# A change to a kernel

A Trainium2 kernel in Tile. Each change is traced through the code before it is run; then its result is given, and at the end why.

## The reference

~~~python
import math
import jax, jax.numpy as jnp
from jax import lax
import numpy as np
D_MODEL = 1024
BATCH = 1
SEQ = 2048
DEPTH = 1
CHUNK = 64
Q_BLOCK = 128
SB_HEADS = 16
SB_HEAD_DIM = 64
SB_WIDTH = SB_HEADS * SB_HEAD_DIM
CV_WIDTH = D_MODEL
CV_KERNEL = 31
LN_EPS = 1e-5
DEEPNORM_ALPHA = (2.0 * DEPTH) ** 0.25
DEEPNORM_BETA = (8.0 * DEPTH) ** -0.25
SPLIT_SIZES = (SB_WIDTH, SB_WIDTH, SB_WIDTH, SB_WIDTH, CV_WIDTH, CV_WIDTH, CV_WIDTH, D_MODEL, D_MODEL)
IN_WIDTH = sum(SPLIT_SIZES)
SPLIT_POINTS = tuple(int(i) for i in np.cumsum(SPLIT_SIZES)[:-1])
kernel_name = "stickbreak_conformer_gated_hybrid"
def _layer_norm(x, g, b):
    xf = x.astype(jnp.float32)
    mu = jnp.mean(xf, axis=-1, keepdims=True)
    var = jnp.mean(jnp.square(xf - mu), axis=-1, keepdims=True)
    y = (xf - mu) * lax.rsqrt(var + LN_EPS) * g.astype(jnp.float32) + b.astype(jnp.float32)
    return y.astype(x.dtype)
def _stick_breaking_attention(q, k, v):
    seq = q.shape[1]
    scale = 1.0 / math.sqrt(q.shape[-1])
    qf = q.astype(jnp.float32) * scale
    kf = k.astype(jnp.float32)
    vf = v.astype(jnp.float32)
    outs = []
    for start in range(0, seq, Q_BLOCK):
        end = start + Q_BLOCK
        logits = jnp.einsum('bqhd,bkhd->bhqk', qf[:, start:end], kf[:, :end])
        t_idx = start + jnp.arange(Q_BLOCK)[:, None]
        s_idx = jnp.arange(end)[None, :]
        mask = s_idx < t_idx
        log_not_beta = jnp.where(mask, jax.nn.log_sigmoid(-logits), 0.0)
        later = lax.cumsum(log_not_beta, axis=3, reverse=True) - log_not_beta
        weights = jnp.where(mask, jnp.exp(jax.nn.log_sigmoid(logits) + later), 0.0)
        outs.append(jnp.einsum('bhqk,bkhd->bqhd', weights, vf[:, :end]))
    return jnp.concatenate(outs, axis=1).astype(q.dtype)
def _causal_depthwise_conv(u, w, b):
    kw = w.shape[0]
    y = lax.conv_general_dilated(
        u, w[:, None, :].astype(u.dtype), window_strides=(1,), padding=[(kw - 1, 0)],
        dimension_numbers=('NWC', 'WIO', 'NWC'), feature_group_count=u.shape[-1])
    return y + b.astype(u.dtype)
def _hybrid_layer(x, w_in, w_sb_proj, conv_w, conv_b, conv_ln_g, conv_ln_b,
                  w_cv_proj, w_out, ln_g, ln_b):
    bsz, seq, _ = x.shape
    h = x @ w_in
    q, k, v, z_sb, c_val, c_gate, z_cv, g_sb, g_cv = jnp.split(h, SPLIT_POINTS, axis=-1)
    to_heads = lambda t: t.reshape(bsz, seq, SB_HEADS, SB_HEAD_DIM)
    o_sb = _stick_breaking_attention(to_heads(q), to_heads(k), to_heads(v)).reshape(bsz, seq, SB_WIDTH)
    y_sb = (o_sb * jax.nn.silu(z_sb)) @ w_sb_proj
    u = c_val * jax.nn.sigmoid(c_gate)
    u = _causal_depthwise_conv(u, conv_w, conv_b)
    u = jax.nn.silu(_layer_norm(u, conv_ln_g, conv_ln_b))
    y_cv = (u * jax.nn.silu(z_cv)) @ w_cv_proj
    merged = jax.nn.sigmoid(g_sb) * y_sb + jax.nn.sigmoid(g_cv) * y_cv
    return _layer_norm(DEEPNORM_ALPHA * x + merged @ w_out, ln_g, ln_b)
def setup_inputs(seed: int = 0) -> dict:
    key = jax.random.key(seed)
    ks = jax.random.split(key, 14)
    n = lambda kk, shape: jax.random.normal(kk, shape, dtype=jnp.float32)
    x = n(ks[0], (BATCH, SEQ, D_MODEL))
    ln_in_g = 1.0 + 0.02 * n(ks[1], (D_MODEL,))
    ln_in_b = 0.02 * n(ks[2], (D_MODEL,))
    w_in = n(ks[3], (DEPTH, D_MODEL, IN_WIDTH)) * D_MODEL ** -0.5
    w_sb_proj = n(ks[4], (DEPTH, SB_WIDTH, D_MODEL)) * (SB_WIDTH ** -0.5) * DEEPNORM_BETA
    conv_w = n(ks[5], (DEPTH, CV_KERNEL, CV_WIDTH)) * CV_KERNEL ** -0.5
    conv_b = 0.02 * n(ks[6], (DEPTH, CV_WIDTH))
    conv_ln_g = 1.0 + 0.02 * n(ks[7], (DEPTH, CV_WIDTH))
    conv_ln_b = 0.02 * n(ks[8], (DEPTH, CV_WIDTH))
    w_cv_proj = n(ks[9], (DEPTH, CV_WIDTH, D_MODEL)) * (CV_WIDTH ** -0.5) * DEEPNORM_BETA
    w_out = n(ks[10], (DEPTH, D_MODEL, D_MODEL)) * (D_MODEL ** -0.5) * DEEPNORM_BETA
    ln_post_g = 1.0 + 0.02 * n(ks[11], (DEPTH, D_MODEL))
    ln_post_b = 0.02 * n(ks[12], (DEPTH, D_MODEL))
    return {"x": x, "ln_in_g": ln_in_g, "ln_in_b": ln_in_b, "w_in": w_in,
            "w_sb_proj": w_sb_proj, "conv_w": conv_w, "conv_b": conv_b,
            "conv_ln_g": conv_ln_g, "conv_ln_b": conv_ln_b, "w_cv_proj": w_cv_proj,
            "w_out": w_out, "ln_post_g": ln_post_g, "ln_post_b": ln_post_b}
def reference(x, ln_in_g, ln_in_b, w_in, w_sb_proj, conv_w, conv_b, conv_ln_g, conv_ln_b,
              w_cv_proj, w_out, ln_post_g, ln_post_b):
    h = _layer_norm(x, ln_in_g, ln_in_b)
    for l in range(DEPTH):
        h = _hybrid_layer(h, w_in[l], w_sb_proj[l], conv_w[l], conv_b[l], conv_ln_g[l],
                          conv_ln_b[l], w_cv_proj[l], w_out[l], ln_post_g[l], ln_post_b[l])
    return h
_first_inputs = setup_inputs
def setup_inputs(seed=0):
    import zlib
    import numpy as np
    out = dict(_first_inputs(seed))
    spreads = {}
    factors = {'ln_in_b': 2.759,
     'conv_b': 8.0,
     'conv_ln_g': 8.0,
     'conv_ln_b': 8.0,
     'ln_post_g': 2.829,
     'ln_post_b': 2.887}
    for name, (base, spread) in spreads.items():
        noise = np.random.default_rng([zlib.crc32(name.encode()), seed]).standard_normal(out[name].shape)
        drawn = base * np.exp(spread * noise) if base else spread * noise
        out[name] = __import__('jax').numpy.asarray(drawn.astype(out[name].dtype))
    for name, factor in factors.items():
        out[name] = (out[name] * factor).astype(out[name].dtype)
    return out
_narrow_inputs = setup_inputs
def setup_inputs(seed=0):
    out = dict(_narrow_inputs(seed))
    wider = {'conv_ln_g': 6.74, 'conv_ln_b': 7.01, 'ln_post_g': 3.18, 'ln_post_b': 3.18}
    for name, times in wider.items():
        mean = out[name].mean()
        out[name] = (mean + times * (out[name] - mean)).astype(out[name].dtype)
    return out
_drawn_inputs = setup_inputs
def setup_inputs(seed=0):
    import zlib
    import numpy as np
    out = dict(_drawn_inputs(seed))
    spreads = {}
    factors = {}
    for name, (base, spread) in spreads.items():
        noise = np.random.default_rng([zlib.crc32(name.encode()), seed]).standard_normal(out[name].shape)
        drawn = base * np.exp(spread * noise) if base else spread * noise
        out[name] = __import__('jax').numpy.asarray(drawn.astype(out[name].dtype))
    for name, factor in factors.items():
        out[name] = (out[name] * factor).astype(out[name].dtype)
    return out
~~~

## The kernel

This version passes the check below.

~~~python
from contextlib import ExitStack
import concourse.bass as bass
import concourse.tile as tile
from concourse import mybir
from concourse.masks import make_identity
from concourse._compat import with_exitstack
F32 = mybir.dt.float32
F32R = mybir.dt.float32r
AF = mybir.ActivationFunctionType
ALU = mybir.AluOpType
P = 128
S = 2048
D = 1024
KB = D // P
CH = 512
NCH = S // CH
HALF = 1024
NPAIR = 8
KW = 31
EPS = 1e-5
ALPHA = 2.0 ** 0.25
QS = 0.125
LOW = 10_000_000
NBW = 4
LEAD = 5.0
LAG = 3
I0 = 1
PACE = 0.8
NQ = 4
R0 = 17
R1 = 3
QW = 256
COL_Q, COL_K, COL_V, COL_Z, COL_CV, COL_CG, COL_ZC, COL_GS, COL_GC = [i * D for i in range(9)]
@with_exitstack
def layer_kernel(ctx: ExitStack, tc, x, w_in, w_sb, w_cv, w_out, vecs, cw, rows, out):
    nc = tc.nc
    PS = bass.MemoryType.PSUM
    ctx.enter_context(tc.manual_schedule(engines={mybir.EngineType.PE}))
    const = ctx.enter_context(tc.tile_pool(name="const", bufs=1))
    ident = const.tile([P, P], F32, name="ident")
    make_identity(nc, ident)
    ones = const.tile([P, P], F32, name="ones")
    nc.gpsimd.memset(ones, 1.0 / D)
    vec = const.tile([P, 5, KB], F32, name="vec")
    nc.sync.dma_start(out=vec, in_=vecs)
    g_in, b_in, c_b, c_g, c_lb = (vec[:, i, :] for i in range(5))
    cwt = const.tile([P, KB, KW], F32, name="cwt")
    nc.sync.dma_start(out=cwt, in_=cw)
    csum = const.tile([P, KB, (KW + 1) // 2], F32, name="csum")
    nc.vector.tensor_copy(out=csum, in_=cwt[:, :, KW - 1::-2])
    nc.vector.tensor_tensor(out=csum[:, :, :KW // 2], in0=csum[:, :, :KW // 2], in1=cwt[:, :, KW - 2::-2], op=ALU.add)
    mhalf = const.tile([P, 1], F32, name="mhalf")
    nc.gpsimd.memset(mhalf, -0.5)
    mrs = const.tile([P, S // P, 2], F32, name="mrs")
    def dram(shape, dt, name):
        return tc.dram_tile(shape, dt, name=name)
    def dma(dst, src):
        nc.sync.dma_start(out=dst.bitcast(F32) if dst.dtype == F32R else dst,
                          in_=src.bitcast(F32) if src.dtype == F32R else src)
    CM = [(c, m) for c in range(NCH) for m in range(KB)]
    asb = {(c, m): dram([P, CH], F32, f"asb{c}_{m}") for c, m in CM}
    acv = {(c, m): dram([P, CH], F32, f"acv{c}_{m}") for c, m in CM}
    mdr = {(c, m): dram([P, CH], F32, f"mdr{c}_{m}") for c, m in CM}
    pdr = {(c, m): dram([P, CH], F32, f"pdr{c}_{m}") for c, m in CM}
    qdr = {(c, m): dram([2, P, CH], F32R, f"qdr{c}_{m}") for c, m in CM}
    kdr = {(c, m): dram([2, P, CH], F32R, f"kdr{c}_{m}") for c, m in CM}
    vdr = {(c, m, a): dram([P, 4, P], F32R, f"vdr{c}_{m}_{a}") for c, m in CM for a in (0, 1)}
    gat = {(c, m, e): dram([P, CH], F32, f"gat{c}_{m}{e}") for c, m in CM for e in ("s", "c", "z", "b", "u")}
    mud = {c: dram([P, CH], F32, f"mud{c}") for c in range(NCH)}
    xdr = {(c, e): dram([P, KB, CH], F32R, f"xdr{c}_{e}") for c in (2, 3) for e in (0, 1)}
    ydr = {(h, m): dram([P, 2, HALF // 2], F32, f"ydr{h}_{m}") for h in (0, 1) for m in range(KB)}
    ydq = {(h, m): dram([P, 2, HALF // 2], F32, f"ydq{h}_{m}") for h in (0, 1) for m in range(KB)}
    def split(src, hi, lo):
        nc.scalar.activation(hi, src, AF.Copy)
        nc.vector.tensor_tensor(out=lo, in0=src, in1=hi.bitcast(F32), op=ALU.subtract)
    def rsqrt_eps(dst, var, n):
        nc.gpsimd.tensor_scalar(out=dst, in0=var, scalar1=EPS, scalar2=None, op0=ALU.add)
        nc.gpsimd.tensor_tensor(out=dst, in0=dst, in1=mhalf.to_broadcast([P, n]), op=ALU.pow)
    xa = ctx.enter_context(tc.tile_pool(name="xa", bufs=2))
    wp = ctx.enter_context(tc.tile_pool(name="wp", bufs=2))
    sg_p = ctx.enter_context(tc.tile_pool(name="sg", bufs=2))
    cv_p = ctx.enter_context(tc.tile_pool(name="cv", bufs=1))
    sm = ctx.enter_context(tc.tile_pool(name="sm", bufs=4))
    mm_p = ctx.enter_context(tc.tile_pool(name="mmp", bufs=2, space=PS))
    tp_p = ctx.enter_context(tc.tile_pool(name="tpp", bufs=2, space=PS))
    def st(dt=F32):
        return sg_p.tile([P, CH], dt, name="st", tag="st", bufs=7)
    def tpt():
        return tp_p.tile([P, CH], F32, name="tp")
    def load_w(src, col):
        hi = wp.tile([P, KB, P], F32R, name="whi", bufs=2)
        lo = wp.tile([P, KB, P], F32R, name="wlo", bufs=2)
        for g in range(2):
            ks = slice(g * 4, g * 4 + 4)
            raw = wp.tile([P, 4, P], F32, name="wraw", bufs=2)
            nc.sync.dma_start(out=raw, in_=src[col // P][:, ks])
            split(raw, hi[:, ks], lo[:, ks])
        return hi, lo
    class Fill:
        def __init__(self):
            self.pieces = []
            self.blocks = []
            self.later = []
        def add(self, cost, fn):
            self.pieces.append((cost, fn))
            for e in self.later:
                e[0] -= 1
            due = [e[1] for e in self.later if e[0] <= 0]
            self.later = [e for e in self.later if e[0] > 0]
            self.pieces += due
        def delay(self, n, cost, fn):
            self.later.append([n, (cost, fn)])
        def weights(self, n):
            if n < len(self.blocks) and "w" not in self.blocks[n]:
                self.blocks[n]["w"] = load_w(*self.blocks[n]["src"])
        def parts(self, src, col, xs, use):
            b = {"src": (src, col)}
            me = len(self.blocks)
            self.blocks.append(b)
            def chunk(c, acts):
                box = {}
                def piece(g):
                    if g == 0:
                        self.weights(me)
                        box["ps"] = mm_p.tile([P, CH], F32, name="mm")
                    wh, wl = b["w"]
                    xh, xl = acts()
                    for kb in (2 * g, 2 * g + 1):
                        for n, (l, r) in enumerate(((wh, xh), (wh, xl), (wl, xh))):
                            nc.tensor.matmul(box["ps"], lhsT=l[:, kb], rhs=r[kb], start=(kb == 0 and n == 0),
                                             stop=(kb == KB - 1 and n == 2))
                    if g == 3:
                        with tc.high_priority(offset=500):
                            use(c, box["ps"])
                return [(1.3, lambda g=g: piece(g)) for g in range(4)]
            return [chunk(c, acts) for c, acts in xs], (0, lambda: self.weights(me + 1))
        def extend(self, pieces):
            for p_ in pieces:
                self.add(*p_)
        def soon(self, items, first=1, every=1):
            for k, p_ in enumerate(items):
                self.delay(first + every * k, *p_)
        def block(self, src, col, xs, use, after=None):
            chunks, nxt = self.parts(src, col, xs, use)
            for n, ((c, _), p_) in enumerate(zip(xs, chunks)):
                for g, piece in enumerate(p_):
                    self.add(*piece)
                    if n == 0 and g == 1:
                        self.add(*nxt)
                if after:
                    after(self, c)
        def pair(self, one, two, first=(), freed=((), ())):
            (a, na), (b, nb) = self.parts(*one), self.parts(*two)
            first = list(first)
            if first:
                self.extend(first[:4])
                for g in range(4):
                    self.extend([a[0][g], b[0][g]] + first[4 + 2 * g:6 + 2 * g])
                    if g == 0:
                        self.add(*na)
                for g in range(4):
                    self.extend([a[1][g]] + first[12 + 2 * g:14 + 2 * g])
            else:
                self.extend(a[0][:2] + [na] + a[0][2:])
                self.extend(b[0][:1])
                self.soon(freed[0])
                self.extend(b[0][1:])
                self.extend(a[1])
            self.extend(b[1][:1] + [nb])
            self.soon(freed[1])
            self.extend(b[1][1:])
    xt = {}
    def half(h):
        return (2 * h + 1, 2 * h)
    def xs(h):
        return [(c, lambda c=c: xt[c]) for c in half(h)]
    def prep(c):
        rows_ = []
        def load(j):
            rb = c * 4 + j
            bs = sm.tile([P, 2, 6], F32, name="bs")
            xr = [kv.tile([P, CH], F32, name="xr", tag="k2" if j < 2 else "v2", bufs=8) for _ in range(2)]
            for q in range(2):
                nc.sync.dma_start(out=xr[q], in_=x[rb * P:(rb + 1) * P, q * CH:(q + 1) * CH])
                nc.vector.bn_stats(out=bs[:, q], in_=xr[q])
            nc.vector.bn_aggr(out=mrs[:, rb], in_=bs)
            rsqrt_eps(mrs[:, rb, 1:2], mrs[:, rb, 1:2], 1)
            for q in range(2):
                nc.vector.tensor_scalar(out=xr[q], in0=xr[q], scalar1=mrs[:, rb, 0:1], scalar2=mrs[:, rb, 1:2],
                                        op0=ALU.subtract, op1=ALU.mult)
            rows_.append(xr)
        def turn(kb):
            xh, xl = xa_tile(xt, c)
            tp = tpt()
            for j in range(4):
                nc.tensor.transpose(out=tp[:, j * P:(j + 1) * P],
                                    in_=rows_[j][kb // 4][:, kb % 4 * P:(kb % 4 + 1) * P], identity=ident)
            f = st()
            nc.scalar.activation(f, tp, AF.Identity, scale=g_in[:, kb:kb + 1], bias=b_in[:, kb:kb + 1])
            split(f, xh, xl)
            if c >= 2:
                dma(xdr[c, 0][:, kb], xh)
                dma(xdr[c, 1][:, kb], xl)
        return [(0, lambda j=j: load(j)) for j in range(4)], [(0.44, lambda kb=kb: turn(kb)) for kb in range(KB)]
    def xa_tile(to, key):
        t = [xa.tile([P, CH], F32R, name=n, bufs=2 * KB) for n in ("xh", "xl")]
        hi, lo = to.setdefault(key, ([], []))
        hi.append(t[0])
        lo.append(t[1])
        return t
    def reprep(c):
        def load(kb):
            if kb == 0:
                xt.pop(c)
            for e, t in enumerate(xa_tile(xt, c)):
                dma(t, xdr[c, e][:, kb])
        return [(0, lambda kb=kb: load(kb)) for kb in range(KB)]
    def use_qk(dr, i):
        def use(c, ps):
            hi, lo = st(F32R), st(F32R)
            split(ps, hi, lo)
            dma(dr[c, i][0], hi)
            dma(dr[c, i][1], lo)
        return use
    def block_v(F, i, h):
        vs = {}
        def use(c, ps):
            vs[c] = st()
            nc.scalar.activation(vs[c], ps, AF.Copy)
        def turn(c):
            tp = tpt()
            for j in range(4):
                nc.tensor.transpose(out=tp[:, j * P:(j + 1) * P], in_=vs[c][:, j * P:(j + 1) * P], identity=ident)
            for a in range(2):
                t = st(F32R)
                tv = t.rearrange("p (b e d) -> p b e d", b=4, e=2)
                split(tp.rearrange("p (b e d) -> p b e d", b=4, e=2)[:, :, a], tv[:, :, a], tv[:, :, 1 - a])
                dma(vdr[c, i, a], tv.rearrange("p b e d -> p b (e d)"))
        F.block(w_in, COL_V + i * P, xs(h), use, after=lambda F, c: F.delay(3, 0.44, lambda: turn(c)))
    def silu_to(i, e):
        def use(c, ps):
            s = st()
            nc.scalar.activation(s, ps, AF.Sigmoid)
            nc.vector.tensor_tensor(out=s, in0=ps, in1=s, op=ALU.mult)
            dma(gat[c, i, e], s)
        return use
    def sig_to(i, e):
        def use(c, ps):
            s = st()
            nc.scalar.activation(s, ps, AF.Sigmoid)
            dma(gat[c, i, e], s)
        return use
    def even_odd(t):
        return t.rearrange("p (e n) -> p n e", e=2)
    def block_u(F, m, h):
        sg = {}
        def use_g(c, ps):
            sg[c] = sg_p.tile([P, CH], F32, name="gt", bufs=2)
            nc.scalar.activation(sg[c], ps, AF.Sigmoid)
        def use_v(c, ps):
            u = st()
            nc.vector.tensor_tensor(out=even_odd(u), in0=ps, in1=sg[c], op=ALU.mult)
            dma(gat[c, m, "u"], u)
            if c == 2 * h:
                slow.extend(conv(m, h))
        F.block(w_in, COL_CG + m * P, xs(h), use_g)
        F.block(w_in, COL_CV + m * P, xs(h), use_v)
    H0, H1 = (KW + 1) // 2, KW // 2
    ysum = {}
    HN = HALF // 2
    def conv(m, h):
        n = HN + H1
        def load():
            u = cv_p.tile([P, 2, HN + H0], F32, name="cu")
            for q in range(2):
                dma(u[:, :, q * 256:(q + 1) * 256], gat[2 * h + q, m, "u"].rearrange("p (e n) -> p e n", e=2))
            if h == 1:
                nc.gpsimd.memset(u[:, :, HN:HN + H1], 0.0)
            else:
                dma(u[:, :, HN:HN + H1], gat[2, m, "u"].rearrange("p (e n) -> p e n", e=2)[:, :, :H1])
            return u
        def run():
            u = load()
            for _ in range(4):
                yield
            d0 = cv_p.tile([P, n], F32, name="cd")
            y = cv_p.tile([P, 2, HN], F32, name="cy")
            u0, u1, y0, y1 = u[:, 0], u[:, 1], y[:, 0], y[:, 1]
            nc.vector.tensor_scalar(out=y1, in0=u1[:, :HN], scalar1=csum[:, m, 0:1], scalar2=c_b[:, m:m + 1],
                                    op0=ALU.mult, op1=ALU.add)
            yield
            def tap(dst, src, j, t, first):
                nc.vector.scalar_tensor_tensor(out=dst, in0=src[:, j:j + HN], scalar=t, in1=first, op0=ALU.mult, op1=ALU.add)
            for j in range(1, H0):
                tap(y1, u1, j, csum[:, m, j:j + 1], y1)
                yield
            nc.vector.tensor_tensor(out=d0, in0=u0[:, :n], in1=u1[:, :n], op=ALU.subtract)
            yield
            nc.vector.tensor_tensor(out=u1[:, :n - 1], in0=u0[:, 1:n], in1=u1[:, :n - 1], op=ALU.subtract)
            yield
            for j in range(H0):
                tap(y0, d0, j, cwt[:, m, KW - 1 - 2 * j:KW - 2 * j], y0 if j else y1)
                yield
            for j in range(H1):
                tap(y1, u1, j, cwt[:, m, KW - 2 - 2 * j:KW - 1 - 2 * j], y1)
                yield
            dma(ydr[h, m], y)
            if m == 0:
                ysum[h] = cv_p.tile([P, 2, HN], F32, name="ys")
                nc.vector.tensor_copy(out=ysum[h], in_=y)
            else:
                nc.vector.tensor_tensor(out=ysum[h], in0=ysum[h], in1=y, op=ALU.add)
        return [run()]
    def conv_mean(h):
        def mean(c):
            ps, mu = tpt(), st()
            nc.tensor.matmul(ps, lhsT=ones, rhs=ysum[h][:, :, c % 2 * 256:c % 2 * 256 + 256], start=True, stop=True)
            nc.scalar.activation(mu, ps, AF.Copy)
            dma(mud[c], mu)
        return [lambda c=c: mean(c) for c in half(h)]
    def conv_ln(c):
        nb = CH // P
        box = {}
        hs = slice(c % 2 * 256, c % 2 * 256 + 256)
        h = c // 2
        def copied(ps):
            dst = sg_p.tile([P, CH], F32, name="mu", bufs=1)
            nc.scalar.activation(dst, ps, AF.Copy)
            return dst
        def s2(m):
            y = st()
            dma(y.rearrange("p (e n) -> p e n", e=2), ydr[h, m][:, :, hs])
            nc.vector.tensor_tensor(out=y, in0=y, in1=box["mu"], op=ALU.subtract)
            dma(ydq[h, m][:, :, hs], y.rearrange("p (e n) -> p e n", e=2))
            nc.scalar.activation(y, y, AF.Square)
            if m == 0:
                box["sq"] = sg_p.tile([P, CH], F32, name="sum", bufs=1)
                nc.vector.tensor_copy(out=box["sq"], in_=y)
            else:
                nc.vector.tensor_tensor(out=box["sq"], in0=box["sq"], in1=y, op=ALU.add)
        def m1():
            box["mu"] = sg_p.tile([P, CH], F32, name="mu", bufs=1)
            dma(box["mu"], mud[c])
        def m2():
            ps = tpt()
            for b in range(nb):
                nc.tensor.matmul(ps[:, b:b + 1], lhsT=box["sq"][:, b * P:(b + 1) * P], rhs=ones[:, 0:1], start=True, stop=True)
            v = sm.tile([P, nb], F32, name="var", bufs=2)
            nc.vector.tensor_copy(out=v, in_=ps[:, :nb])
            rsqrt_eps(v, v, nb)
            box["v"] = v
        def m3():
            ps = tpt()
            rb = st()
            nc.vector.tensor_copy(out=rb.rearrange("p (b r) -> p b r", b=nb), in_=box["v"].unsqueeze(2).to_broadcast([P, nb, P]))
            for b in range(nb):
                nc.tensor.matmul(ps[:, b * P:(b + 1) * P], lhsT=rb[:, b * P:(b + 1) * P], rhs=ident, start=True, stop=True)
            box["rs"] = copied(ps)
        def s3(m):
            y, s, z = st(), st(), st()
            dma(y.rearrange("p (e n) -> p e n", e=2), ydq[h, m][:, :, hs])
            dma(z, gat[c, m, "z"])
            nc.vector.tensor_tensor(out=y, in0=y, in1=box["rs"], op=ALU.mult)
            nc.scalar.activation(s, y, AF.Sigmoid, scale=c_g[:, m:m + 1], bias=c_lb[:, m:m + 1])
            nc.scalar.activation(y, y, AF.Identity, scale=c_g[:, m:m + 1], bias=c_lb[:, m:m + 1])
            nc.vector.tensor_tensor(out=y, in0=y, in1=s, op=ALU.mult)
            nc.vector.tensor_tensor(out=z, in0=even_odd(y), in1=z, op=ALU.mult)
            dma(acv[c, m], z)
        wait = [lambda: None] * 3
        return ([m1] + wait + [(lambda m=m: s2(m)) for m in range(KB)] + wait + [m2] + wait + [m3]
                + [(lambda m=m: s3(m)) for m in range(KB)])
    def attention(at, kv, lg_p, pv_p):
        dd = at.tile([P, HALF + 1], F32, name="dd", bufs=1)
        nc.gpsimd.memset(dd, 0.0)
        nc.vector.tensor_copy(out=dd[:, 1:129], in_=ident)
        zero = at.tile([P, 1], F32, name="zero", bufs=1)
        nc.gpsimd.memset(zero, 0.0)
        def head(i, a, h):
            k2, v2, qd, ql = {}, {}, {}, {}
            chunks = half(h)
            def load():
                for c in chunks:
                    qs = slice(a * 64, a * 64 + 64)
                    qd[c] = kv.tile([P, CH], F32R, name="qd", bufs=4)
                    for e in range(2):
                        dma(qd[c][e * 64:e * 64 + 64], qdr[c, i][0][qs])
                    ql[c] = kv.tile([64, CH], F32R, name="ql", bufs=4)
                    dma(ql[c], qdr[c, i][1][qs])
                for c in ([1, 0, 2, 3] if h == 0 else [3, 2]):
                    k2[c] = kv.tile([P, CH], F32R, name="k2", bufs=8)
                    for e in range(2):
                        dma(k2[c][e * 64:e * 64 + 64], kdr[c, i][e][qs])
                    v2[c] = kv.tile([P, 4, P], F32R, name="v2", bufs=8)
                    dma(v2[c], vdr[c, i, a])
            po = {}
            steps = []
            for qc in (2 * chunks[0] + 1, 2 * chunks[0], 2 * chunks[1] + 1, 2 * chunks[1]):
                r0 = qc * QW
                pieces = [(r0, HALF), (HALF, S)] if h == 0 else [(r0, S)]
                prev = {}
                for pi, (lo, hi) in enumerate(pieces):
                    steps.append(make_step(i, a, qc, lo, hi, pi == 0, pi == len(pieces) - 1, k2, v2, qd, ql, po, prev,
                                           load if not steps else None))
            return steps
        def make_step(i, a, qc, lo, hi, diag, last, k2, v2, qd, ql, po, prev, load):
            c, q = qc // 2, qc % 2
            hs = slice(a * 64, a * 64 + 64)
            ls = slice(64 - a * 64, 128 - a * 64)
            tiles = {}
            items_l = []
            for j in range(2):
                s0 = lo + (j * P if diag else 0)
                segs = []
                s = s0
                while s < hi:
                    e = min(hi, (s // CH + 1) * CH)
                    segs.append((s, e))
                    s = e
                for n, (s, e) in enumerate(segs):
                    def fn(j=j, s0=s0, s=s, e=e, first=(n == 0), end=(n == len(segs) - 1)):
                        if load and first and j == 0:
                            load()
                        if first:
                            nb = at.tile([P, HALF + 1], F32, name="nb", bufs=NBW)
                            be = at.tile([P, HALF], F32, name="be", bufs=2)
                            tiles[j] = nb, be
                            if diag:
                                nc.gpsimd.memset(nb[:, 0:1], 0.0)
                            else:
                                nc.gpsimd.tensor_copy(out=nb[:, 0:1], in_=prev[j])
                        nb, be = tiles[j]
                        w = e - s
                        kc, ko = s // CH, s % CH
                        js = slice(q * QW + j * P, q * QW + (j + 1) * P)
                        lg = lg_p.tile([P, CH], F32, name="lg")
                        nc.tensor.matmul(lg[:, :w], lhsT=qd[c][:, js], rhs=k2[kc][:, ko:ko + w], start=True, stop=False)
                        nc.tensor.matmul(lg[:, :w], lhsT=ql[c][:, js], rhs=k2[kc][0:64, ko:ko + w], start=False, stop=True)
                        o = s - s0
                        nc.scalar.activation(nb[:, 1 + o:1 + o + w], lg[:, :w], AF.Sigmoid, scale=-QS)
                        nc.scalar.activation(be[:, o:o + w], lg[:, :w], AF.Sigmoid, scale=QS)
                        if end:
                            w = hi - s0
                            n = w if last else w + 1
                            nc.vector.tensor_tensor_scan(
                                out=nb[:, :n], data0=nb[:, :n], data1=dd[:, :n] if diag else zero.to_broadcast([P, n]),
                                initial=1.0, op0=ALU.mult, op1=ALU.add)
                            if not last:
                                prev[j] = nb[:, w:w + 1]
                            nc.vector.tensor_tensor(out=nb[:, :w], in0=nb[:, :w], in1=be[:, :w], op=ALU.mult)
                    items_l.append((0.43 * (e - s) / CH, fn))
            items_t = []
            nt = (hi - lo) // 256
            for t in range(nt):
                box = {}
                def turn(t=t, box=box):
                    tp = tpt()
                    at_ = 0
                    box["mm"] = []
                    for sb in (1, 0):
                        off = t * 256 + sb * P
                        o0 = at_
                        for j in range(2):
                            if diag and j * P > off:
                                continue
                            so = off - (j * P if diag else 0)
                            nc.tensor.transpose(out=tp[:, at_:at_ + P], in_=tiles[j][0][:, so:so + P], identity=ident)
                            at_ += P
                        box["mm"].append((lo + off, o0, at_ - o0))
                    th = at.tile([P, CH], F32R, name="th", bufs=2)
                    tl = at.tile([P, CH], F32R, name="tl", bufs=2)
                    with tc.high_priority(offset=500):
                        split(tp[:, :at_], th[:, :at_], tl[:, :at_])
                    box["t"] = th, tl
                def pv(t=t, box=box):
                    if c not in po:
                        po[c] = pv_p.tile([P, CH], F32, name="pv")
                    o = po[c][:, q * QW:(q + 1) * QW]
                    for n, (s, o0, w) in enumerate(box["mm"]):
                        lv = v2[s // CH][:, (s % CH) // P]
                        for e, tt in enumerate(box["t"]):
                            nc.tensor.matmul(o[:, :w], lhsT=lv, rhs=tt[:, o0:o0 + w],
                                             start=(diag and t == 0 and n == 0 and e == 0),
                                             stop=(last and t == nt - 1 and n == 1 and e == 1))
                    if last and t == nt - 1 and q == 0:
                        with tc.high_priority(offset=500):
                            done(i, a, c, po.pop(c), hs, ls)
                items_t.append(((0.33 if diag and t == 0 else 0.44, turn), (0.33 if diag and t == 0 else 0.44, pv)))
            return items_l, items_t
        def done(i, a, c, ps, hs, ls):
            s, g, z = st(), st(), st()
            nc.scalar.activation(s[hs], ps[ls], AF.Copy)
            dma(z[hs], gat[c, i, "b"][hs])
            nc.vector.tensor_tensor(out=g[hs], in0=ps[hs], in1=s[hs], op=ALU.add)
            nc.vector.tensor_tensor(out=g[hs], in0=g[hs], in1=z[hs], op=ALU.mult)
            dma(asb[c, i][hs], g[hs])
        return head
    def weave_attention(steps):
        ls = []
        pos = 0
        for n, (li, ti) in enumerate(steps):
            for k, it in enumerate(li):
                ls.append((pos + k * len(ti) / len(li) - LEAD, n, it))
            pos += len(ti)
        outl, np_ = [], 0
        queue = []
        pos = 0
        tile_of = []
        for n, (li, ti) in enumerate(steps):
            for t, (turn, pv) in enumerate(ti):
                while np_ < len(ls):
                    p, m, it = ls[np_]
                    if not (m <= n or (p <= pos and 2 * (m + 1) <= 2 * n + NBW)):
                        break
                    outl.append((n, m, it))
                    np_ += 1
                if len(queue) == 2:
                    outl.append((n, n, queue.pop(0)))
                outl.append((n, n, turn))
                queue.append(pv)
                pos += 1
        return outl + [(n, n, it) for it in queue]
    acts = {}
    def load_acts(key, src, c):
        def load(m):
            hi, lo = xa_tile(acts, key)
            raw = st()
            dma(raw, src[c, m])
            split(raw, hi, lo)
        return [(0, lambda m=m: load(m)) for m in range(KB)]
    def branch(n, h):
        def use_s(m):
            def use(c, ps):
                g = st()
                dma(g, gat[c, m, "s"])
                nc.vector.tensor_tensor(out=g, in0=ps, in1=g, op=ALU.mult)
                dma(pdr[c, m], g)
            return use
        def use_c(m):
            def use(c, ps):
                g, a = st(), st()
                dma(g, gat[c, m, "c"])
                dma(a, pdr[c, m])
                nc.vector.tensor_tensor(out=g, in0=ps, in1=g, op=ALU.mult)
                nc.vector.tensor_tensor(out=g, in0=g, in1=a, op=ALU.add)
                dma(mdr[c, m], g)
            return use
        src, use = (w_sb, use_s) if n == "s" else (w_cv, use_c)
        return [(src, m * P, [(c, lambda c=c: acts[n, c]) for c in half(h)], use(m)) for m in range(KB)]
    srcs = {"s": asb, "c": acv, "m": mdr}
    def run(F, blks, freed):
        F.pair(*blks[:2])
        for b in blks[2:-2]:
            F.block(*b)
        F.pair(*blks[-2:], freed=freed)
    def loads(n, h):
        return [load_acts((n, c), srcs[n], c) for c in half(h)]
    def fill_qkv(F, h, i, first=None):
        one = (w_in, COL_K + i * P, xs(h), use_qk(kdr, i))
        two = (w_in, COL_Q + i * P, xs(h), use_qk(qdr, i))
        if first is not None:
            F.pair(one, two, first)
        else:
            F.block(*one)
            F.block(*two)
        block_v(F, i, h)
        F.delay(9, 0, lambda: ready.__setitem__((h, i), True))
    ready = {}
    slow = []
    F = Fill()
    n_done = [0]
    marks = []
    pace = [0]
    def newest():
        return next((i for i in reversed(nc.cur_bb.bb.instructions) if i.engine == mybir.EngineType.DVE), None)
    def slow_step():
        marks.append(newest())
        pace[0] += PACE
        if not slow or pace[0] < 1:
            pace[0] = min(pace[0], 1.0)
            return
        pace[0] -= 1
        with tc.high_priority(offset=-800), tc.issue_after(marks[max(0, len(marks) - 1 - LAG)]):
            while slow and next(slow[0], slow) is slow:
                slow.pop(0)
    def emit_fill(to):
        while n_done[0] < min(to, len(F.pieces)):
            cost, fn = F.pieces[n_done[0]]
            fn()
            n_done[0] += 1
            if cost > 1:
                slow_step()
    with ExitStack() as s2:
        kv = s2.enter_context(tc.tile_pool(name="kv", bufs=2))
        at = s2.enter_context(tc.tile_pool(name="at", bufs=2))
        lg_p = s2.enter_context(tc.tile_pool(name="lgp", bufs=2, space=PS))
        pv_p = s2.enter_context(tc.tile_pool(name="pvp", bufs=2, space=PS))
        head = attention(at, kv, lg_p, pv_p)
        blocks = {"z": (COL_Z, "b"), "c": (COL_ZC, "z"), "g": (COL_GS, "s"), "h": (COL_GC, "c")}
        def args(h, e, m):
            col, dst = blocks[e]
            return w_in, col + m * P, xs(h), (silu_to if e in "zc" else sig_to)(m, dst)
        def other(h, e, m):
            if e == "u":
                block_u(F, m, h)
            else:
                F.block(*args(h, e, m))
        steps, spans = [], []
        norm = conv_mean(1) + conv_ln(3) + conv_ln(2)
        preps = {c: prep(c) for c in range(NCH)}
        for h in (1, 0):
            (rows1, turn1), (rows0, turn0) = preps[2 * h + 1], preps[2 * h]
            if h:
                F.extend(rows1)
                F.add(0, lambda: [F.weights(n) for n in (0, 1)])
                F.extend(rows0)
                fill_qkv(F, h, 0, turn1 + turn0)
            else:
                fill_qkv(F, h, 0, ())
            begin = len(F.pieces) + (6 if h else 0)
            if spans:
                spans.append((spans[-1][1], begin))
            others = [(e, m) for m in range(KB) for e in ("uch" if h else "ucgh")]
            for i in range(NPAIR):
                last = i == NPAIR - 1
                if last:
                    tail = [args(h, *others.pop()), args(h, *others.pop())]
                    if h:
                        F.soon(preps[1][0], 2, 3)
                        F.soon(preps[0][0], R0, R1)
                other(h, "z", i)
                if not last:
                    fill_qkv(F, h, i + 1)
                for _ in range(3 if h else 4):
                    if not others:
                        break
                    other(h, *others.pop(0))
                    if h == 0 and i >= I0:
                        for q in range(NQ):
                            if norm:
                                F.delay(1 + 2 * q, 0.1, norm.pop(0))
                if last:
                    F.pair(*tail, freed=(preps[1][1], preps[0][1]) if h else (reprep(3), reprep(2)))
            end = len(F.pieces)
            if h == 0:
                run(F, [args(1, "g", m) for m in range(KB)], loads("s", 1))
                run(F, branch("s", 1), loads("c", 1))
                run(F, branch("c", 1), ((), ()))
                end = len(F.pieces) - 40
            np_ = NPAIR - 1 if h else NPAIR
            spans += [(begin + (end - begin) * i // np_, begin + (end - begin) * (i + 1) // np_) for i in range(np_)]
            for i in range(NPAIR):
                for a in range(2):
                    steps += [((0 if h else NPAIR) + i, st_) for st_ in head(i, a, h)]
        pair_of = [p_ for p_, _ in steps]
        items = weave_attention([st_ for _, st_ in steps])
        work = {}
        for n, _, (cost, _) in items:
            work[pair_of[n]] = work.get(pair_of[n], 0) + cost
        seen = {}
        at_fill = 0
        for n, own, (cost, fn) in items:
            p_ = pair_of[n]
            lo, hi = spans[p_]
            k = seen.get(p_, 0)
            seen[p_] = k + cost
            at_fill = max(at_fill, lo + int((hi - lo) * k / work[p_]))
            emit_fill(at_fill)
            o_ = pair_of[own]
            while (1 - o_ // NPAIR, o_ % NPAIR) not in ready:
                at_fill = n_done[0] + 1
                emit_fill(at_fill)
            fn()
    with ExitStack() as s2:
        cp = s2.enter_context(tc.tile_pool(name="cp", bufs=1))
        mo_p = s2.enter_context(tc.tile_pool(name="mo", bufs=4, space=PS))
        bc = cp.tile([P, 4, D], F32, name="bc")
        woh = cp.tile([P, KB, D], F32R, name="woh")
        wol = cp.tile([P, KB, D], F32R, name="wol")
        def load_out(kb):
            raw = cv_p.tile([P, 2 * (HN + H0)], F32, name="raw", tag="cu")[:, :D]
            nc.sync.dma_start(out=raw, in_=w_out[kb * P:(kb + 1) * P, :])
            split(raw, woh[:, kb], wol[:, kb])
        def load_rows():
            nc.sync.dma_start(out=bc, in_=rows.unsqueeze(0).to_broadcast([P, 4, D]))
            for q in range(2):
                nc.scalar.activation(bc[:, q], bc[:, q], AF.Copy, scale=ALPHA)
        F.delay(50, 0, load_rows)
        for kb in range(KB):
            F.delay(6 + 7 * kb, 0, lambda kb=kb: load_out(kb))
        def output(F, c, freed):
            def unit(j, z, q, g, box):
                def fn():
                    rb = c * 4 + j
                    mh, ml = acts["m", c]
                    js = slice(j * P, (j + 1) * P)
                    if q == 0 and g == 0:
                        z.append(cv_p.tile([P, D], F32, name="z", tag="cy") if j % 2 else cp.tile([P, D], F32, name="z"))
                        nc.sync.dma_start(out=z[0], in_=x[rb * P:(rb + 1) * P, :])
                        nc.vector.tensor_scalar(out=z[0], in0=z[0], scalar1=mrs[:, rb, 0:1], scalar2=mrs[:, rb, 1:2],
                                                op0=ALU.subtract, op1=ALU.mult)
                        nc.vector.tensor_tensor(out=z[0], in0=z[0], in1=bc[:, 0], op=ALU.mult)
                        nc.vector.tensor_tensor(out=z[0], in0=z[0], in1=bc[:, 1], op=ALU.add)
                    if g == 0:
                        box["ps"] = mo_p.tile([P, CH], F32, name="mo")
                    ps = box["ps"]
                    qs = slice(q * CH, (q + 1) * CH)
                    for kb in (2 * g, 2 * g + 1):
                        for n, (a, b) in enumerate(((mh, woh), (mh, wol), (ml, woh))):
                            nc.tensor.matmul(ps, lhsT=a[kb][:, js], rhs=b[:, kb, qs], start=(kb == 0 and n == 0),
                                             stop=(kb == KB - 1 and n == 2))
                    if g < 3:
                        return
                    zs = z[0][:, qs]
                    nc.vector.tensor_tensor(out=zs, in0=ps, in1=zs, op=ALU.add)
                    if q == 0:
                        z.append(sm.tile([P, 2, 6], F32, name="bs"))
                    nc.vector.bn_stats(out=z[1][:, q], in_=zs)
                    if q == 1:
                        finish(rb, *z)
                return fn
            def finish(rb, z, bs):
                mv = sm.tile([P, 2], F32, name="mv")
                nc.vector.bn_aggr(out=mv, in_=bs)
                rsqrt_eps(mv[:, 1:2], mv[:, 1:2], 1)
                nc.vector.tensor_scalar(out=z, in0=z, scalar1=mv[:, 0:1], scalar2=mv[:, 1:2],
                                        op0=ALU.subtract, op1=ALU.mult)
                nc.vector.tensor_tensor(out=z, in0=z, in1=bc[:, 2], op=ALU.mult)
                nc.vector.tensor_tensor(out=z, in0=z, in1=bc[:, 3], op=ALU.add)
                nc.sync.dma_start(out=out[rb * P:(rb + 1) * P, :], in_=z)
            for j in range(4):
                z = []
                for q in range(2):
                    box = {}
                    for g in range(4):
                        F.add(1.3, unit(j, z, q, g, box))
                        if j == 3 and q == 1 and g == 0:
                            F.soon(freed)
        norm = conv_mean(0) + conv_ln(1) + conv_ln(0)
        for k in range(len(norm)):
            F.delay(8 + 2 * k, 0.1, norm[k])
        for l in loads("s", 0):
            F.extend(l)
        run(F, branch("s", 0), loads("m", 1))
        output(F, 3, loads("c", 0)[0])
        output(F, 2, loads("c", 0)[1])
        run(F, branch("c", 0), loads("m", 0))
        output(F, 1, ())
        output(F, 0, ())
        assert not F.later
        emit_fill(len(F.pieces))
def kernel(**inputs):
    import numpy as np
    import concourse.bacc as bacc
    from concourse.bass_utils import run_bass_kernel_spmd
    def chan(v):
        return v.reshape(KB, P).T
    def wblocks(w):
        return w.reshape(KB, P, -1, P).transpose(2, 1, 0, 3)
    a = {n: np.asarray(v) for n, v in inputs.items()}
    ins = {
        "x": a["x"][0, ::-1],
        "w_in": wblocks(a["w_in"][0]),
        "w_sb": wblocks(a["w_sb_proj"][0]),
        "w_cv": wblocks(a["w_cv_proj"][0]),
        "w_out": a["w_out"][0],
        "vecs": np.stack([chan(a["ln_in_g"]), chan(a["ln_in_b"]), chan(a["conv_b"][0]), chan(a["conv_ln_g"][0]),
                          chan(a["conv_ln_b"][0])], axis=1),
        "cw": a["conv_w"][0].T.reshape(KB, P, KW).transpose(1, 0, 2),
        "rows": np.stack([a["ln_in_g"], a["ln_in_b"], a["ln_post_g"][0], a["ln_post_b"][0]]),
    }
    ins = {n: np.ascontiguousarray(v) for n, v in ins.items()}
    nc = bacc.Bacc("TRN2", target_bir_lowering=False, num_devices=1)
    args = [nc.dram_tensor(f"in_{n}", v.shape, mybir.dt.from_np(v.dtype), kind="ExternalInput").ap() for n, v in ins.items()]
    args.append(nc.dram_tensor("out_0", (S, D), F32, kind="ExternalOutput").ap())
    with tile.TileContext(nc) as tc:
        layer_kernel(tc, *args)
    r = run_bass_kernel_spmd(nc, [{f"in_{n}": v for n, v in ins.items()}], core_ids=[0])
    return np.ascontiguousarray(r.results[0]["out_0"][::-1])[None]
~~~

## The check

Each version is built for the chip and then run in the instruction-level simulator with its race detector on. The run must end, and the outputs must be finite and agree with the reference within bounds. A version can fail by a data race, a semaphore race, a deadlock, NaN or inf, wrong values, a read of memory that it has not written, or a refusal by the build. The simulator fills memory that was never written with NaN and refuses most reads of bytes that still belong to an earlier tile. Tile gives a tile its slot at its first write; tiles of one tag take their slots in the order in which the code first writes them, while other ready work may be reordered; a deadlock over slots is found when the kernel is built.

## Change 1, to the kernel above

~~~diff
--- before.py
+++ after.py
@@ -26,7 +26,13 @@
 LAG = 3
 I0 = 1
 PACE = 0.8
-NQ = 4
+NQ = 2
+W1 = 6
+N1 = 2
+O0 = 20
+O1 = 5
+B0 = 62
+N0 = 12
 R0 = 17
 R1 = 3
 QW = 256
@@ -366,7 +372,7 @@
             nc.vector.tensor_tensor(out=y, in0=y, in1=s, op=ALU.mult)
             nc.vector.tensor_tensor(out=z, in0=even_odd(y), in1=z, op=ALU.mult)
             dma(acv[c, m], z)
-        wait = [lambda: None] * 3
+        wait = [lambda: None] * W1
         return ([m1] + wait + [(lambda m=m: s2(m)) for m in range(KB)] + wait + [m2] + wait + [m3]
                 + [(lambda m=m: s3(m)) for m in range(KB)])
     def attention(at, kv, lg_p, pv_p):
@@ -643,8 +649,9 @@
             end = len(F.pieces)
             if h == 0:
                 run(F, [args(1, "g", m) for m in range(KB)], loads("s", 1))
+                F.soon([(0.1, it) for it in conv_mean(0) + conv_ln(1) + conv_ln(0)], N0, N1)
                 run(F, branch("s", 1), loads("c", 1))
-                run(F, branch("c", 1), ((), ()))
+                run(F, branch("c", 1), loads("s", 0))
                 end = len(F.pieces) - 40
             np_ = NPAIR - 1 if h else NPAIR
             spans += [(begin + (end - begin) * i // np_, begin + (end - begin) * (i + 1) // np_) for i in range(np_)]
@@ -677,16 +684,16 @@
         woh = cp.tile([P, KB, D], F32R, name="woh")
         wol = cp.tile([P, KB, D], F32R, name="wol")
         def load_out(kb):
-            raw = cv_p.tile([P, 2 * (HN + H0)], F32, name="raw", tag="cu")[:, :D]
+            raw = cv_p.tile([P, 2 * (HN + H0)], F32, name="raw", tag="cu")[:, :D] if kb % 2 else cv_p.tile([P, D], F32, name="raw", tag="ys")
             nc.sync.dma_start(out=raw, in_=w_out[kb * P:(kb + 1) * P, :])
             split(raw, woh[:, kb], wol[:, kb])
         def load_rows():
             nc.sync.dma_start(out=bc, in_=rows.unsqueeze(0).to_broadcast([P, 4, D]))
             for q in range(2):
                 nc.scalar.activation(bc[:, q], bc[:, q], AF.Copy, scale=ALPHA)
-        F.delay(50, 0, load_rows)
+        F.delay(B0, 0, load_rows)
         for kb in range(KB):
-            F.delay(6 + 7 * kb, 0, lambda kb=kb: load_out(kb))
+            F.delay(O0 + O1 * kb, 0, lambda kb=kb: load_out(kb))
         def output(F, c, freed):
             def unit(j, z, q, g, box):
                 def fn():
@@ -735,11 +742,6 @@
                         F.add(1.3, unit(j, z, q, g, box))
                         if j == 3 and q == 1 and g == 0:
                             F.soon(freed)
-        norm = conv_mean(0) + conv_ln(1) + conv_ln(0)
-        for k in range(len(norm)):
-            F.delay(8 + 2 * k, 0.1, norm[k])
-        for l in loads("s", 0):
-            F.extend(l)
         run(F, branch("s", 0), loads("m", 1))
         output(F, 3, loads("c", 0)[0])
         output(F, 2, loads("c", 0)[1])
~~~

### Trace

1. The hunks, in order.
- Constants: `NQ` 4→2; new `W1=6`, `N1=2`, `O0=20`, `O1=5`, `B0=62`, `N0=12`.
- `wait` in `conv_ln`: 6 empty items instead of 3, used three times per list.
- `conv_mean(0) + conv_ln(1) + conv_ln(0)` is queued after the `"g"` run, with delays 12+2k. It touches `ysum[0]`, `ydr`, `ydq`, `mud`, `acv[1|0]` and tags `mu`, `sum`, `st`, `tp`.
- `loads("s", 0)` becomes the `freed` of `branch("c", 1)`. It reads `asb[1|0, m]` and writes tags `xh`, `xl`.
- `load_out`: even `kb` stages in tag `ys` as `[P, D]`; odd `kb` stays in `cu`.
- `load_rows` delay 62; `load_out` delays 20+5·kb.
- The old `norm` and `loads("s", 0)` block at the end is removed.

2. Length of `norm = conv_mean(1) + conv_ln(3) + conv_ln(2)`. One `conv_ln` returns `[m1] + wait + s2×8 + wait + [m2] + wait + [m3] + s3×8`. That was 1+3+8+3+1+3+1+8 = 28 items and is now 1+6+8+6+1+6+1+8 = 37. `norm` grows from 2+56 = 58 to 2+74 = 76.

3. How many items leave `norm`? The only consumer is `F.delay(1 + 2 * q, 0.1, norm.pop(0))`, under `if h == 0 and i >= I0` and `for q in range(NQ)`, once per `other(h, *others.pop(0))`.
- For h=0, `others` has 8×4 = 32 entries.
- i=0 takes 4 with no pop, since `I0 = 1`.
- i=1 takes 4, giving 8 pops (items 0–7).
- i=4 ends at item 31, and i=6 ends at item 47, with 28 entries gone.
- i=7: `tail` removes 2 entries (`h7`, `g7`). The loop takes `u7` and `c7`, then `if not others: break`. That gives 4 pops, items 48–51.

The total is 26 trips × `NQ`. The passing code has 104 ≥ 58; the new code has 52 < 76.

4. Which 24 items stay behind? Items 0–1 are the means and items 2–38 are all of `conv_ln(3)`, so `acv[3, m]` is complete. Item 39 is `m1` of chunk 2, items 40–45 are waits, and items 46–51 are `s2(0)` to `s2(5)`. Left over are `s2(6)`, `s2(7)`, `m2`, `m3`, twelve waits and all eight `s3(m)`: 2+2+12+8 = 24, which agrees. Does anything drain the rest? The new `F.soon` builds its own list for half 0, and no later line names `norm`. `assert not F.later` sees only items that were queued, so it does not fire.

5. Who writes `acv[2, m]`? The only writer is `dma(acv[c, m], z)` at the end of `s3`, which is never emitted for c=2. Who reads it? `run(F, branch("s", 1), loads("c", 1))` passes `load_acts(("c", 2), acv, 2)` as `freed[1]`, because `half(1) = (3, 2)`. Each load runs `dma(raw, src[c, m])` and then `split(raw, hi, lo)`. Eight DRAM tiles of `[128, 512]` fp32 are read with no writer, and the simulator fills such memory with NaN.
- `split` carries the NaN into `xh` and `xl`.
- The `w_cv` matmuls carry it into `mm`.
- `use_c` carries it into `mdr[2, m]`.
- `output(F, 2, …)` carries it into kernel rows 1024–1535 of `out`.

This holds on every schedule.

6. Does the cut list jam a slot first? Chunk 2 writes one `mu` tile and one `sum` tile, both `bufs=1`. Their last accessor is `s2(5)`, after which they can be released. The next `mu` tile comes from `m1` of `conv_ln(1)`, later in code order. No cycle forms, and no closure reads a missing `box` key because `m3` and `s3` never run.

7. Is `ysum[0]` complete before the moved `conv_mean(0)`? A `conv` has 4+1+15+1+1+16+15 = 53 yields. At `PACE = 0.8` that is about 66 pieces of cost 1.3, and a block has 8 such pieces.
- h=1: 64 blocks, 512 pieces. The first `u` ends at piece 72 and the eighth conv ends near 72+530 = 602.
- `conv_mean(1)` is popped after `u1` of h=0, near piece 656, which is later than 602.
- h=0: `u_m` ends at 584+72m, so `u6` ends at 1016 and its conv ends near 1082.
- `u7` ends at block 133, piece 1064. Its conv runs from 1082 to about 1149.
- The `"g"` run ends at piece 512+576+64 = 1152, and the first mean follows 12 adds later.

The last add into `ysum[0]` and `dma(ydr[0, 7], y)` precede the readers by roughly a dozen pieces. The margin is thin but it holds.

8. Does the half-0 list finish in time? It has 76 items, and the last delay is 12+150 = 162 adds. Each `run` of 8 blocks makes 72 adds, so two runs give 144 and the list ends 18 adds into `branch("s", 0)`. `acv[1]` is first loaded at the end of `output(F, 3, …)`, and `acv[0]` at the end of `output(F, 2, …)`. Both are written by then.

9. Can `loads("s", 0)` be emitted before the last `done` writes `asb`? After `self.soon(freed[0])` in the final pair come 3+4+2+3 = 12 adds, 8 loads of chunk 1, 3 loads of chunk 0 and 6 norm items, 29 pieces in all. `end = len(F.pieces) - 40` keeps `at_fill` below them, so they are emitted by the final `emit_fill`, after all attention. The other 5 loads of chunk 0 fall due within the first 5 adds of `branch("s", 0)`, which use chunk 1 only, and `a[1]` comes later. For slots, with `bufs=16`, chunk 1's tiles take the slots of `acts["c", 3]`. Its last readers are `b[0]`, and `b[0][g]` is emitted ahead of loads 2g and 2g+1 or depends on nothing in them. The order is sound.

10. Tag `ys`. `[P, D]` fp32 is 4096 B, equal to `[P, 2, 512]`, so the pool does not grow. Its previous owner `ysum[0]` is last read by the two means, at adds 12 and 14 of `branch("s", 1)`, long before `load_out(0)`. Each `raw` is fully written by its DMA before `split` reads it.

11. Delays. `load_out(7)` is due at add 55 and `load_rows` at add 62. The first reader of `bc`, `woh` and `wol` is the first unit of `output(F, 3, …)`, at add 73. Both land in time.

12. Weighing. Steps 6 to 11 close. Steps 3 to 5 give one certain fault: the second half of `conv_ln(2)` is never emitted, and `acv[2, m]` is read unwritten. These are DRAM tiles with no earlier owner in the printed code, so the stated behaviour is the NaN fill rather than the refusal of another tile's bytes. A report at the DMA as an unwritten read is the second possibility, and the Trainium skill does not say which comes first. The forecast is NaN, starting at `dma(raw, src[c, m])` for chunk 2 and reaching a quarter of the output rows.

Verdict before the run: it produces NaN or inf (chance of passing: 2 in 100).

### Result

The version produced NaN or inf.

~~~text
NonfiniteError: acv2_0_127 has 65536 nan elements, 100%
~~~

## Trying a fix

Steps 3 to 5 found this fault: `acv2_0` is `acv[2, 0]`, and 65536 is all 128 × 512 elements. Twenty-six trips with `NQ = 2` emit 52 of 76 items. A repair needs 76 pops; three per trip supplies them and keeps `W1 = 6`.

~~~diff
--- before.py
+++ after.py
@@ -27,5 +27,5 @@
 I0 = 1
 PACE = 0.8
-NQ = 2
+NQ = 3
 W1 = 6
 N1 = 2
~~~

Three pops on 26 trips give 78, enough for all 76 items, so each `s3(m)` of chunk 2 writes `acv[2, m]` before its load. The means keep delays 1 and 3. The density stays below the passing version's four. No pool, tag or slot is added. The remaining risk is a fault that the NaN hid, chiefly the thin margin between the last `conv` and the moved `conv_mean(0)`, about a dozen pieces, or the moved loads. Chance of passing: 90 in 100.

The patched version passed the check.

The run confirms that `NQ = 3` drains `norm` and that no other fault shows in the simulator; the patched version was not run on a chip. The patch cures the fault and adds no ordering for its own sake. It gives up part of the thinning from four pops to two. The thin margin on `ysum[0]` passed but was not tested alone. An `assert not norm` after the loop would guard the same slip.

## Why change 1 failed

The rule comes from the code: 26 × `NQ` must reach the length of `norm`, because nothing empties that list after its loop. With three pops per trip the last item leaves on trip 26, ahead of `loads("c", 1)`. The original kernel was protected by its surplus, 104 pops for 58 items.

A chip would be harmed too (not run): the code feeds unwritten DRAM into the `w_cv` matmuls for rows 1024–1535 of `out`.

The trace in hindsight. Steps 3 to 5 decided it, and they hold. The message settles the doubt in step 12: the unwritten DRAM tile is reported as NaN, not as a refused read. It names the DRAM tile itself, so the spread through `split`, `mdr` and `out` described in step 5 is not shown.

Step 7 rested on approximate piece counts for the margin on `ysum[0]`. The patched version leaves that order in place and passed, which agrees with the step but does not measure the margin. The trace named no second fault, and the run showed none.

To carry over. When a change lengthens a list of deferred work or lowers the number of pops per loop trip, count trips × pops against the new length, since this loop has no final drain. Then check whether the items left over include the only writer of a buffer that is read later.
